# A change to a kernel

A Trainium2 kernel in raw Bass. Each change is traced through the code before it is run; then its result is given, and at the end why.

## The inputs

From the reference program:

~~~python
D_MODEL = 1024
BATCH = 1
SEQ = 512
DEPTH = 1
ROPE_THETA = 500000.0
NORM_EPS = 1e-6
BLOCK_Q = 128
MLA_HEADS = 8
MLA_NOPE_DIM = 64
MLA_ROPE_DIM = 32
MLA_QK_DIM = MLA_NOPE_DIM + MLA_ROPE_DIM
MLA_V_DIM = 64
MLA_Q_RANK = 384
MLA_KV_RANK = 256
MLA_WIDTH = MLA_HEADS * MLA_V_DIM
DIFF_HEADS = 4
DIFF_HEAD_DIM = 64
DIFF_V_DIM = 2 * DIFF_HEAD_DIM
DIFF_ROT_DIM = DIFF_HEAD_DIM // 4
DIFF_QK_WIDTH = DIFF_HEADS * 2 * DIFF_HEAD_DIM
DIFF_WIDTH = DIFF_HEADS * DIFF_V_DIM
N_BRANCHES = 2
IN_SIZES = (MLA_Q_RANK, MLA_KV_RANK, MLA_ROPE_DIM, DIFF_QK_WIDTH, DIFF_QK_WIDTH, DIFF_WIDTH, N_BRANCHES * D_MODEL)
IN_WIDTH = MLA_Q_RANK + MLA_KV_RANK + MLA_ROPE_DIM + 2 * DIFF_QK_WIDTH + DIFF_WIDTH + N_BRANCHES * D_MODEL
FFN_HIDDEN = ((-(-8 * D_MODEL // 3) + 255) // 256) * 256
CHUNK = 64
Q_BLOCK = 128
HEAD_DIM = 64
FOX_HEADS = 8
DSA_HEADS = 8
IDX_HEADS = 8
IDX_DIM = 32
TOPK_MAX = 256
ROPE_FRACTION = 4
D_FF = 2816
N_SUBLAYERS = 3
FOX_WIDTH = FOX_HEADS * HEAD_DIM
def setup_inputs(seed=0):
    out = dict(first_inputs(seed))
    for name, value in second_inputs(seed + 1).items():
        if name != "x":
            out[name + "_2"] = value
    return out
def setup_inputs(seed=0):
    import zlib
    import numpy as np
    out = dict(_drawn_inputs(seed))
    spreads = {}
    factors = {'norm_mix_g': 3.104,
     'b_gate': 3.25,
     'mla_q_norm_g': 8.0,
     'mla_kv_norm_g': 8.0,
     'diff_lambda_k1': 8.0,
     'diff_lambda_q2': 8.0,
     'diff_subln_g': 6.659,
     'norm_ffn_g': 4.01,
     'norm_final_g': 2.887,
     'ada_b_2': 3.695,
     'norm_g_2': 4.34,
     'fox_f_bias_2': 64.0,
     'fox_qk_g_2': 8.0,
     'dsa_qk_g_2': 8.0}
    for name, (base, spread) in spreads.items():
        noise = np.random.default_rng([zlib.crc32(name.encode()), seed]).standard_normal(out[name].shape)
        drawn = base * np.exp(spread * noise) if base else spread * noise
        out[name] = jnp.asarray(drawn.astype(out[name].dtype))
    for name, factor in factors.items():
        out[name] = (out[name] * factor).astype(out[name].dtype)
    return out
~~~

## The kernel

This version passes the check below. Parts that the changes do not touch are left out, as marked.

~~~python
from contextlib import ExitStack
import numpy as np
import concourse.bass as bass
from concourse import mybir
F32 = mybir.dt.float32
F32R = mybir.dt.float32r
I32 = mybir.dt.int32
BF16 = mybir.dt.bfloat16
ALU = mybir.AluOpType
ACT = mybir.ActivationFunctionType
AX = mybir.AxisListType.X
P = 128
S = 512
D = 1024
DT = D // P
FF = 2816
FT = FF // P
NB = S // P
EPS = 1e-6
# ... lines 20 to 27 left out
COLS = {}
# ... lines 29 to 33 left out
    COLS[_name] = (_at, _n)
    _at += _n
NCOLS = _at
SQUARES = ("ident", "ones", "halves", "rot_a", "rot_p", "rot_i", "rot_m", "causal", "chunked")
NSQ = len(SQUARES)
# ... lines 39 to 50 left out
def build(nc, wst, ada, xT, cols_d, squares_d, pos1_d, pos2_d, lams_d, out):
    ctx = ExitStack()
    with ctx:
        used_sems = {}
        def sem(name):
            if name not in used_sems:
                used_sems[name] = ctx.enter_context(nc.semaphore(name))
            return used_sems[name]
        region = ctx.enter_context(nc.sbuf_tensor("region", [P, 207 * KB // 4], F32))
        base = 0
        if nc.sbuf_base - 207 * KB > 0:
            base = nc.sbuf_base - 207 * KB
# ... lines 63 to 69 stand in the diff
        XH, XL = at("XH", 16, [P, DT, S], F32R), at("XL", 32, [P, DT, S], F32R)
        RAW = [at(f"RAW{j}", 48 + 4 * j, [P, 1024]) for j in range(3)]
        HI = [at(f"HI{j}", 60 + 4 * j, [P, 1024], F32R) for j in range(3)]
        LO = [at(f"LO{j}", 72 + 4 * j, [P, 1024], F32R) for j in range(3)]
        ADA = [at(f"ADA{j}", 84 + 4 * j, [P, 1024]) for j in range(2)]
        ACC = at("ACC", 92, [P, 1024])
        RB = at("RB", 96, [P, 2, S])
        SQ = at("SQ", 100, [P, 2, S])
        Y = at("Y", 104, [P, 2, S])
        T = at("T", 108, [P, 2, S])
        SQC = at("SQC", 112, [P, NSQ, P])
        CO = at("CO", 116.5, [P, NCOLS])
        MOD = at("MOD", 117.25, [P, 9 * DT])
        SM = at("SM", 117.625, [P, 96])
        IDENT_B, CAUSAL_B = at("IDENT_B", 206, [P, P], BF16), at("CAUSAL_B", 206.25, [P, P], BF16)
        SM2 = at("SM2", 206.5, [P, 48])
        A0 = 118
# ... lines 87 to 101 left out
        VM = at("VM", A0 + 28, [P, NB, S])
        KM = [at("KM0", A0 + 80, [P, 4, S]), at("KM1", A0, [P, 4, S])]
# ... lines 104 to 109 stand in the diff
        IQ, IK, DK2 = at("IQ", A0 + 48, [P, 2, S]), at("IK", A0 + 52, [P, S]), at("DK2", A0 + 54, [P, S])
        DVW = at("DVW", A0 + 56, [P, NB, 72])
# ... lines 112 to 130 left out
        SQV = {n: SQC[:, k, :] for k, n in enumerate(SQUARES)}
        def col(name, k=0, n=1, rows=slice(0, P)):
            a = COLS[name][0] + k
            return CO[rows, a:a + n]
        NMX, NBI, RSU, RIN = (SM[:, 4 * k:4 * k + 4] for k in range(4))
        LAM = SM[:, 16:24]
        SSD = SM[:, 24:40]
        RSD = SM[:, 40:56]
        M8 = SM[:, 56:64]
        GM = SM[:, 64:72]
        HG = SM[:, 72:80]
        PIH = SM[:, 80:81]
        EPSC = SM[:, 81:82]
        CND = SM[:, 88:96]
        FOXQ_G, DSAQ_G = SM[:, 82:83], SM[:, 83:84]
# ... lines 146 to 154 stand in the diff
        SPLIT_TB = np.cumsum([0] + [n[0] if n[4] is not None else 0 for n in NORMS]).tolist()
        def repeat(eng, times, body):
# ... lines 157 to 192 left out
        XA = {"out1": 0, "down1": DT, "down2": 2 * DT, "out2": 3 * DT, "down3": 4 * DT}
        OUT_T = [(OD, OTH1, OTL1, 4, 1), (OM, OTH1, OTL1, 0, 0), (OF, OTH2, OTL2, 0, 2), (OS, OTH2, OTL2, 4, 3)]
# ... lines 195 to 204 stand in the diff
                for j in range(3):
                    sp.wait_ge(sem("lo_ready"), 3 * i + j + 1)
                    sp.dma_start(RAW[j][:], wst[3 * i + (j + 3)]).then_inc(sem(f"raw{j}"), 16)
            repeat(sp, (NCH - 3) // 3, more)
            for n in range(3 + (NCH - 3) // 3 * 3, NCH):
                sp.wait_ge(sem("lo_ready"), n - 2)
                sp.dma_start(RAW[n % 3][:], wst[n]).then_inc(sem(f"raw{n % 3}"), 16)
            for t in range(DT):
                sp.wait_ge(sem("x_added"), XA["down3"] + t + 1)
                sp.dma_start(out[:, t, :], X[:, t, :]).then_inc(sem("stored"), 16)
            sp.wait_ge(sem("stored"), 16 * DT)
# ... lines 216 to 222 stand in the diff
                for j in range(2):
                    pool.wait_ge(sem("ada_added"), 2 * i + j + 1)
                    pool.dma_start(ADA[j][:], ada[2 * i + (j + 2)]).then_inc(sem(f"ada{j}"), 16)
            pool.wait_ge(sem("rotated"), 1)
            pool.wait_ge(sem("split_lo"), SPLIT_TB[3])
# ... lines 228 to 232 left out
            pool.dma_start(POS2[:].bitcast(I32), pos2_d.partition_broadcast(P)).then_inc(sem("pos_loaded"), 16)
# ... lines 234 to 238 left out
            def link(ins):
                pool_steps[0] += 1
                ins.then_inc(sem("f_link"), 1)
                pool.wait_ge(sem("f_link"), pool_steps[0])
# ... lines 243 to 250 left out
            for k, s in ((2, 1.0), (3, -1.0)):
                pool.tensor_scalar(FW[0:8, k, :], FW[0:8, a, :], s, None, ALU.mult).then_inc(sem("f_scaled"), 1)
# ... lines 253 to 256 left out
        def _(pe):
            mm = nc.tensor.matmul
# ... lines 259 to 264 left out
            def split_product(bank, w, blocks, tiles, moving, first=True, last=True, between={}):
                hi, lo = HI[w][:], LO[w][:]
# ... lines 267 to 280 left out
            def keep_warm(n):
                for _ in range(n):
                    mm(PS[:, 5, :], SQV["ident"], SQC[:, 0:4, :].rearrange("p n m -> p (n m)"), start=True,
                       stop=True)
            def norm(k):
                keep_warm(WARM[k][0])
# ... lines 287 to 305 stand in the diff
                if k:
                    pe.wait_ge(sem("normed"), NTB[k])
                for b in range(NB):
                    tok = slice(b * P, (b + 1) * P)
                    ins = nc.tensor.transpose(PS[:, 6, tok], RB[:, 1, tok], SQV["ident"])
                ins.then_inc(sem("rstd"), 1)
            def behind(k, n0, banks):
                ws = [chunk(n0 + g, 0, 0) for g in range(2)]
                for t in range(DT):
                    pe.wait_ge(sem("split_lo"), SPLIT_TB[k] + t + 1)
                    for g in range(2):
                        ins = split_product(PS[:, banks[g], :], ws[g], (t,), (t,), (XH, XL), first=t == 0,
                                            last=t == DT - 1)
                        if t == DT - 1:
                            used(ins)
            def rotate(q, src, perm, bank):
                mm(PS[:, bank, :], SQV[perm], src, start=True, stop=True).then_inc(sem("rot_mm"), 1)
# ... lines 323 to 348 left out
            def project_in2():
# ... lines 350 to 352 left out
                def spread(k):
# ... lines 354 to 357 left out
                    for b in range(NB):
                        tok = slice(b * P, (b + 1) * P)
                        ins = nc.tensor.transpose(PS[:, 4, tok], RB[:, q % 2, tok], SQV["ident"])
# ... lines 361 to 389 left out
                for j in range(IN2_STEPS):
# ... lines 391 to 399 left out
                        amid[4] = lambda: rotation(turning[0])
                    if j >= DOTS_FROM:
# ... lines 402 to 408 stand in the diff
                    if j == len(IN2):
                        pe.wait_ge(sem("in_copied"), e0 + len(IN2))
                        pe.wait_ge(sem("rot_read"), ROT_BASE["in2"] + len(ROT2))
                    if j >= len(IN2):
                        used(value_rows(j - len(IN2), w, amid))
                        continue
                    if j >= 3:
                        pe.wait_ge(sem("in_copied"), e0 + j - 2)
                    used(split_product(PS[:, j % 3, :], w, range(8), range(8), (XH, XL), between=amid))
# ... lines 418 to 474 left out
            def attention(a):
                at_ = ATT[a]
                n0 = FIRST["gates2"] + DT * (a - 2)
                def gate_blocks(u, part):
# ... lines 479 to 485 left out
                    ins = split_product(PS[:, 7, :], (n0 + u // 4) % 3, (b,), (b,), (XH, XL),
                                        first=b == 0, last=b == 7)
# ... lines 488 to 523 left out
            def turn(a):
                src, _, _, _, g = OUT_T[a]
# ... lines 526 to 566 left out
            def ffn(f, k):
                all_released()
                n0 = FIRST[f"up{f + 1}"]
                def three(i, tiles=3):
                    for j in range(tiles):
                        if not (isinstance(i, int) and i == 0):
                            pe.wait_ge(sem("hid"), 3 * i + (FT * f + j - 2))
                        if isinstance(i, int) and i == 0 and j == 0:
                            behind(k, n0, (0, 1))
                            continue
                        for g in range(2):
                            w = chunk(n0 + 2 * j + g, 6, i)
                            if f == 0 and j == 2 and g == 1 and tiles == 3:
                                ada_sum_loop(i)
                            used(split_product(PS[:, 2 * j + g, :], w, range(8), range(8), (XH, XL)))
                def ada_sum_loop(i):
                    pe.wait_ge(sem("ada_added"), 8 * i + 24)
                    pe.wait_ge(sem("mod"), i + 2)
                    for t in range(8):
                        ins = mm(PS[:, 7, t:t + 1], ACC[:, t * P:(t + 1) * P], SQV["ones"][:, 0:1],
                                 start=True, stop=True)
                    ins.then_inc(sem("ada_summed"), 1)
                three(0)
                with pe.Fori(1, 7) as i:
                    three(i)
                three(7, tiles=1)
                pe.wait_ge(sem("hid"), FT * f + FT - 2)
                released["hid"] += FT
                n0 = FIRST[f"down{f + 1}"]
                def two(i):
                    for j in range(2):
                        if not (isinstance(i, int) and i == 0):
                            pe.wait_ge(sem("x_added"), 2 * i + (XA[f"down{f + 1}"] + j - 1))
                        for g, blocks in enumerate(LAST_DOWN):
                            w = chunk(n0 + 3 * j + g, 6, i)
                            if isinstance(i, int) and i == 0 and j == 0:
                                pe.wait_ge(sem("hid_lo"), FT * f + 8 * g + blocks)
                            used(split_product(PS[:, 2 + j, :], w, range(blocks), range(8 * g, 8 * g + blocks),
                                               (HIDH, HIDL), first=g == 0, last=g == 2))
                two(0)
# ... lines 607 to 613 stand in the diff
            all_released()
            pe.wait_ge(sem("rotated"), len(ROT1))
            attention(0)
            pe.wait_ge(sem("onorm"), NU)
            pe.wait_ge(sem("split_lo"), SPLIT_TB[3])
# ... lines 619 to 641 left out
            out_proj(0, MH1, ML1)
            norm(3)
# ... lines 644 to 652 stand in the diff
            pe.wait_ge(sem("hnormed"), len(NRM2))
            pe.wait_ge(sem("dots_read"), NDOTS)
# ... lines 655 to 661 left out
            turn(3)
            pe.wait_ge(sem("turned_lo"), 16)
# ... lines 664 to 671 stand in the diff
            def split_hi(n0, step=0, i=0):
                n0 += 2
                if isinstance(i, int):
                    n0, step, i = n0 + step * i, 0, 0
                    if n0 >= NCH:
                        return
                if step == 0:
                    act.wait_ge(sem(f"raw{n0 % 3}"), 16 * (n0 // 3 + 1))
                    if n0 >= 3:
                        act.wait_ge(sem("chunk_used"), n0 - 2)
                else:
                    act.wait_ge(sem(f"raw{n0 % 3}"), (16 * step // 3) * i + 16 * (n0 // 3 + 1))
                    act.wait_ge(sem("chunk_used"), step * i + (n0 - 2))
                A(HI[n0 % 3][:], RAW[n0 % 3][:], ACT.Copy).then_inc(sem("hi_ready"), 1)
            def square(k, t, i=0):
                src = NORMS[k][1]
                if isinstance(i, int):
                    t, i = t + 2 * i, 0
                    if t >= 2:
                        act.wait_ge(sem("sum_added"), SAB[k] + t - 1)
                    elif k:
                        act.wait_ge(sem("sq_summed"), k)
# ... lines 694 to 700 stand in the diff
                g, oh = NORMS[k][3:5]
                act.wait_ge(sem("normed"), NTB[k] + t + 1)
                if isinstance(g, str):
                    A(oh[:, t, :], Y[:, t % 2, :], ACT.Copy).then_inc(sem("split_hi"), 1)
                else:
                    shift = 3 * g * DT + t
                    A(oh[:, t, :], Y[:, t % 2, :], ACT.Identity, bias=MOD[:, shift:shift + 1])\
                        .then_inc(sem("split_hi"), 1)
# ... lines 709 to 722 stand in the diff
                act.wait_ge(sem("angle"), k + 1)
                A(tab[:, 1, :], Y[:, 0, :], ACT.Sin).then_inc(sem("sin"), 1)
                A(Y[:, 1, :], Y[:, 0, :], ACT.Abs).then_inc(sem("absolute"), 1)
                act.wait_ge(sem("absolute"), k + 1)
                A(tab[:, 0, :], Y[:, 1, :], ACT.Sin, bias=PIH, scale=-1.0).then_inc(sem("table"), 1)
            def token_copies(n0, nchunks, dest, width):
                for j in range(nchunks):
                    split_hi(n0 + j)
                act.wait_ge(sem("chunk_used"), n0 + nchunks)
                for b in range(NB):
                    A(dest[:, b, :], PS[:, b, 0:width], ACT.Copy).then_inc(sem("v_copied"), 1)
# ... lines 734 to 754 left out
            def project_in2():
                n0 = FIRST["in2"]
                for j in range(IN2_STEPS):
# ... lines 758 to 765 left out
                    if j == FORGET_AT:
                        act.wait_ge(sem("f_z"), 1)
                        A(FW[0:8, 1, :], FW[0:8, 0, :], ACT.Abs).then_inc(sem("f_act"), 1)
                        act.wait_ge(sem("f_act"), 1)
                        A(FW[0:8, 2, :], FW[0:8, 1, :], ACT.Exp, scale=-1.0).then_inc(sem("f_act"), 1)
                        act.wait_ge(sem("f_act"), 2)
                        A(FW[0:8, 3, :], FW[0:8, 2, :], ACT.Ln, bias=1.0).then_inc(sem("f_act"), 1)
# ... lines 773 to 810 left out
            def attention(a):
                at_ = ATT[a]
                n0 = FIRST["gates2"] + DT * (a - 2)
                for u in range(NU + 2):
# ... lines 815 to 821 left out
                    if u >= 2:
# ... lines 823 to 827 left out
                        A(at_["PT"][v % 2][:, 0:n], PS[:, 3 + v % 2, 0:n], ACT.Copy).then_inc(sem("pt_copied"), 1)
# ... lines 829 to 841 left out
            def turn(a):
                src, oh, ol, f0, g = OUT_T[a]
                for f in range(4):
                    k = 4 * g + f
                    act.wait_ge(sem("turned"), k + 1)
                    A(oh[:, f0 + f, :], PS[:, 6 + k % 2, :], ACT.Copy,
                      scale=GM[:, 0:1] if a == 0 else 1.0).then_inc(sem("turned_hi"), 1)
            def merge(b):
                n0 = FIRST[f"merge{b + 1}"]
                def pair(i):
                    for j in range(2):
                        for g in range(2):
                            split_hi(n0 + 3 * j + g, 6, i)
                            act.wait_ge(sem("chunk_used"), 6 * i + (n0 + 3 * j + g + 1))
                            if b == 0:
                                bias = CO[:, bass.ds(COLS["b_gate"][0] + DT * g + j + 2 * i, 1)]
                            else:
                                bias = 0.0
                            if not (isinstance(i, int) and 8 * b + 2 * i + j == 0):
                                act.wait_ge(sem("merged"), 2 * i + (DT * b + j))
                            A(T[:, g, :], PS[:, 4 * j + g, :], ACT.Sigmoid, bias=bias).then_inc(sem("gate"), 1)
                        if isinstance(i, int) and j == 0:
                            turn(1)
                            turn(0)
                        split_hi(n0 + 3 * j + 2, 6, i)
                        act.wait_ge(sem("merged"), 2 * i + (8 * b + j + 1))
                        A((MH1, MH2)[b][:, bass.ds(2 * i + j, 1), :], Y[:, j:j + 1, :], ACT.Copy)\
                            .then_inc(sem("merged_hi"), 1)
                pair(0)
# ... lines 871 to 877 stand in the diff
                        act.wait_ge(sem("x_added"), XA[f"out{b + 1}"] + m)
                        square(k, m - 1)
                act.wait_ge(sem("x_added"), XA[f"out{b + 1}"] + DT)
                norm(k, first=DT - 1)
            def ffn(f):
                n0 = FIRST[f"up{f + 1}"]
                def three(i, tiles=3):
                    for j in range(tiles):
                        split_hi(n0 + 2 * j, 6, i)
                        if not (isinstance(i, int) and i == 0 and j == 0):
                            hidden(3 * i + (j - 1))
                        act.wait_ge(sem("chunk_used"), 6 * i + (n0 + 2 * j + 1))
                        A(SILU[j], PS[:, 2 * j, :], ACT.Silu).then_inc(sem("silu"), 1)
                        split_hi(n0 + 2 * j + 1, 6, i)
                def hidden(t):
                    act.wait_ge(sem("hid"), t + (FT * f + 1))
                    A(HIDH[:, bass.ds(t, 1), :], Y[:, 0:1, :], ACT.Copy).then_inc(sem("hid_hi"), 1)
                three(0)
                with act.Fori(1, 7) as i:
                    three(i)
                three(7, tiles=1)
                hidden(FT - 1)
                n0 = FIRST[f"down{f + 1}"]
                def two(i):
                    for j in range(2):
                        for g in range(3):
# ... lines 904 to 910 stand in the diff
                    table(3, TAB_I2)
                with act.Fori(1, 3) as i:
                    two(i)
# ... lines 914 to 931 stand in the diff
                split_hi(FIRST["uq"] + j)
                act.wait_ge(sem("chunk_used"), FIRST["uq"] + j + 1)
                for r in range(2):
                    m = 2 * j + r
                    if m < 4:
                        A(QM[0:64, 2 * m, :], PS[0:64, m, :], ACT.Copy, scale=MLA_SCALE).then_inc(sem("half_copied"), 1)
                        A(QM[0:64, 2 * m + 1, :], PS[64:128, m, :], ACT.Copy, scale=MLA_SCALE).then_inc(sem("proj_copied"), 1)
                    else:
                        A(Y[:, m - 4, :], PS[:, m, :], ACT.Copy, scale=MLA_SCALE).then_inc(sem("proj_copied"), 1)
            split_hi(FIRST["uk"])
            act.wait_ge(sem("chunk_used"), FIRST["uk"] + 1)
            for m in range(4):
                for r in range(2):
                    h = 2 * m + r
                    A(KM[h // 4][0:64, h % 4, :], PS[64 * r:64 * r + 64, m, :], ACT.Copy)\
# ... lines 947 to 950 left out
            A(RSD, SSD, ACT.Sqrt, bias=EPSC, scale=1.0 / P).then_inc(sem("diff_std"), 1)
            act.wait_ge(sem("g_sub_scaled"), 1)
# ... lines 953 to 959 stand in the diff
            attention(3)
# ... lines 961 to 964 left out
            ffn(2)
        @block.vector
        def _(v):
            V = nc.vector
            def split_lo(n0, step=0, i=0):
                n0 += 2
                if isinstance(i, int):
                    n0, step, i = n0 + step * i, 0, 0
                    if n0 >= NCH:
                        return
# ... lines 975 to 981 stand in the diff
            def add_square(k, t, i=0):
                if isinstance(i, int):
                    t, i = t + 2 * i, 0
                    if t:
                        v.wait_ge(sem("sum_added"), SAB[k] + t)
                else:
                    v.wait_ge(sem("sum_added"), 2 * i + (SAB[k] + t))
# ... lines 989 to 994 stand in the diff
                    v.wait_ge(sem("rstd"), k)
                V.tensor_copy(RB[:, 1, :].rearrange("p (b n) -> p b n", b=NB),
                              NR.unsqueeze(2).to_broadcast([P, NB, P])).then_inc(sem("expanded"), 1)
            def norm(k):
# ... lines 999 to 1022 stand in the diff
                if s > 0:
                    v.wait_ge(sem("split_hi"), s)
# ... lines 1025 to 1030 stand in the diff
                V.scalar_tensor_tensor(out=Y[:, t % 2, :], in0=src[:, t, :], scalar=scale, in1=PS[:, 6, :],
                                       op0=ALU.mult, op1=ALU.mult).then_inc(sem("normed"), 1)
            def lo(k, t):
                g, oh, ol = NORMS[k][3:]
                v.wait_ge(sem("split_hi"), SPLIT_TB[k] + t + 1)
                if not isinstance(g, str):
                    shift = 3 * g * DT + t
                    V.scalar_tensor_tensor(out=ol[:, t, :], in0=Y[:, t % 2, :], scalar=MOD[:, shift:shift + 1],
                                           in1=oh[:, t, :].bitcast(F32), op0=ALU.add, op1=ALU.subtract)\
                        .then_inc(sem("split_lo"), 1)
                    return
                V.tensor_tensor(ol[:, t, :], Y[:, t % 2, :], oh[:, t, :].bitcast(F32), ALU.subtract)\
                    .then_inc(sem("split_lo"), 1)
            steps = [0]
            def link(ins):
                steps[0] += 1
                ins.then_inc(sem("dve_link"), 1)
                v.wait_ge(sem("dve_link"), steps[0])
# ... lines 1049 to 1053 left out
            def angles(k, pos, freq):
                if k % 2:
                    v.wait_ge(sem("table"), k)
                link(V.tensor_scalar(Y[:, 1, :], pos, col(freq), None, ALU.mult))
                link(V.tensor_scalar(RB[:, 1, :], Y[:, 1, :], 1.0 / two_pi, MAGIC, ALU.mult, ALU.add))
                link(V.tensor_scalar(RB[:, 1, :], RB[:, 1, :], -MAGIC, None, ALU.add))
                for c in (C1, C2, C3):
                    link(V.scalar_tensor_tensor(out=Y[:, 1, :], in0=RB[:, 1, :], scalar=-c, in1=Y[:, 1, :],
                                                op0=ALU.mult, op1=ALU.add))
                V.tensor_scalar(Y[:, 0, :], Y[:, 1, :], 3.1415925, -3.1415925, ALU.min, ALU.max)\
                    .then_inc(sem("angle"), 1)
            def ada_piece(a0, step=0, i=0):
# ... lines 1066 to 1078 left out
                if kt == 0:
                    V.tensor_scalar(ACC[:], ADA[j][:], CND[:, 0:1], None, ALU.mult).then_inc(sem("ada_added"), 1)
# ... lines 1081 to 1092 left out
            def rope(q, bank, dst, tab, rows=slice(0, P), signal="rotated"):
                v.wait_ge(sem("rot_mm"), q + 1)
                ins = V.tensor_tensor(T[rows, 0, :], PS[rows, bank, :], tab[rows, 1, :], ALU.mult)
# ... lines 1096 to 1125 left out
                        v.wait_ge(sem("rstd"), k + 1)
                        scaled(k, j - first)
                        lo(k, j - first)
            def head_norm(k):
# ... lines 1130 to 1133 left out
                if t[0] in ("foxq", "foxk"):
                    dst = QF if t[0] == "foxq" else KF
                    g = FOXQ_G if t[0] == "foxq" else col("fox_g", 1)
                    for r in range(2):
                        rows = slice(64 * r, 64 * r + 64)
                        ins = V.scalar_tensor_tensor(
                            out=dst[0:64, 2 * t[1] + r, :], in0=R[rows, k % 4, :], scalar=g[rows, :],
                            in1=roots[rows, :], op0=ALU.mult, op1=ALU.mult)
                elif t[0] == "dsaq":
                    ins = V.scalar_tensor_tensor(out=t[1], in0=R[:, k % 4, :], scalar=DSAQ_G,
                                                 in1=roots, op0=ALU.mult, op1=ALU.mult)
                else:
                    ins = V.scalar_tensor_tensor(out=MISC[0:64, :], in0=MISC[0:64, :],
# ... lines 1147 to 1231 left out
            def attention(a):
                at_ = ATT[a]
                for u in range(NU + 3):
# ... lines 1235 to 1246 left out
                    if u >= 3:
# ... lines 1248 to 1256 left out
                        if a == 0:
                            dst = OD[:, i, (h // 2) * P:(h // 2 + 1) * P]
                            if h % 2:
                                ins = V.scalar_tensor_tensor(out=dst, in0=o, scalar=r, in1=dst, op0=ALU.mult,
# ... lines 1261 to 1267 left out
            def turn(a):
                src, oh, ol, f0, g = OUT_T[a]
                for f in range(4):
                    k = 4 * g + f
                    v.wait_ge(sem("turned_hi"), k + 1)
                    if a == 0:
                        ins = V.scalar_tensor_tensor(out=ol[:, f0 + f, :], in0=PS[:, 6 + k % 2, :], scalar=GM[:, 0:1],
                                                     in1=oh[:, f0 + f, :].bitcast(F32), op0=ALU.mult,
                                                     op1=ALU.subtract)
                    else:
                        ins = V.tensor_tensor(ol[:, f0 + f, :], PS[:, 6 + k % 2, :],
# ... lines 1279 to 1288 left out
            def merge(b):
                n0 = FIRST[f"merge{b + 1}"]
                mh, ml = ((MH1, ML1), (MH2, ML2))[b]
                def pair(i):
                    for j in range(2):
# ... lines 1294 to 1308 left out
                        V.tensor_tensor(Y[:, j, :], T[:, 0, :], T[:, 1, :], ALU.add).then_inc(sem("merged"), 1)
# ... lines 1310 to 1316 left out
            def merge_piece(i, j):
                kt = 2 * i + j
                if isinstance(i, int):
# ... lines 1320 to 1322 left out
                v.wait_ge(sem("ada_added"), kt)
                V.scalar_tensor_tensor(out=ACC[:], in0=ADA[j][:], scalar=CND[:, bass.ds(kt, 1)], in1=ACC[:],
# ... lines 1325 to 1331 stand in the diff
                for m in range(DT):
                    split_lo(n0 + m)
# ... lines 1334 to 1336 left out
                    if b == 0:
                        V.tensor_tensor(X[:, m, :], X[:, m, :], PS[:, m % 4, :], ALU.add)\
# ... lines 1339 to 1349 left out
            def ffn(f):
                n0 = FIRST[f"up{f + 1}"]
                def three(i, tiles=3):
                    for j in range(tiles):
# ... lines 1354 to 1356 left out
                        split_lo(n0 + 2 * j, 6, i)
# ... lines 1358 to 1360 left out
                        if earlier:
                            low(3 * i + (j - 1))
# ... lines 1363 to 1368 stand in the diff
                            ada_take(i + 2, loop=True)
                def multiply(i, j):
                    v.wait_ge(sem("chunk_used"), 6 * i + (n0 + 2 * j + 2))
                    v.wait_ge(sem("silu"), 3 * i + (FT * f + j + 1))
                    if not (isinstance(i, int) and FT * f + 3 * i + j == 0):
                        v.wait_ge(sem("hid_lo"), 3 * i + (FT * f + j))
                    V.tensor_tensor(Y[:, 0, :], SILU[j % 3], PS[:, 2 * (j % 3) + 1, :], ALU.mult)\
                        .then_inc(sem("hid"), 1)
                def low(t):
                    v.wait_ge(sem("hid_hi"), t + (FT * f + 1))
                    V.tensor_tensor(HIDL[:, bass.ds(t, 1), :], Y[:, 0:1, :], HIDH[:, bass.ds(t, 1), :].bitcast(F32),
                                    ALU.subtract).then_inc(sem("hid_lo"), 1)
# ... lines 1381 to 1385 left out
                low(FT - 1)
# ... lines 1387 to 1389 left out
                if f == 1:
                    v.wait_ge(sem("pos_loaded"), 32)
                    link(V.tensor_copy(POS2[:], POS2[:].bitcast(I32)))
# ... lines 1393 to 1399 stand in the diff
                            split_lo(n0 + 3 * j + g, 6, i)
                        v.wait_ge(sem("chunk_used"), 6 * i + (n0 + 3 * j + 3))
                        bank = PS[:, 2 + j:3 + j, :]
                        xt = X[:, bass.ds(2 * i + j, 1), :]
                        gate = (0, 2, 8)[f] * DT
                        if f == 0:
                            V.tensor_tensor(xt, xt, bank, ALU.add).then_inc(sem("x_added"), 1)
                        else:
                            V.scalar_tensor_tensor(out=xt, in0=bank,
# ... lines 1409 to 1415 stand in the diff
                with v.Fori(1, 3) as i:
# ... lines 1417 to 1454 stand in the diff
                split_lo(FIRST["dv1"] + j)
            v.wait_ge(sem("lam_exp"), 1)
            link(V.tensor_tensor(LAM[:, 4:5], LAM[:, 3:4], LAM[:, 2:3], ALU.subtract))
            link(V.tensor_scalar(LAM[:, 4:5], LAM[:, 4:5], -(0.8 - 0.6), None, ALU.add))
            attention(0)
            V.tensor_scalar(GM[:, 0:1], col("g_sub"), 1.0 - (0.8 - 0.6), None, ALU.mult)\
# ... lines 1461 to 1463 left out
            for r in range(2):
# ... lines 1465 to 1467 left out
                for h in range(4):
                    rows = slice(32 * h, 32 * h + 32)
                    ins = V.tensor_tensor(QM[64:96, 4 * r + h, :], T[rows, 0, :], T[rows, 1, :], ALU.add)
                ins.then_inc(sem("q_rotated"), 1)
                v.wait_ge(sem("q_rotated"), r + 1)
            split_lo(FIRST["uv"])
            attention(1)
            v.wait_ge(sem("g_sub_scaled"), 1)
# ... lines 1476 to 1482 stand in the diff
            project_in2()
            V.tensor_copy(MASK[0][:], SQV["chunked"]).then_inc(sem("selected"), 1)
            v.wait_ge(sem("scored"), NDOTS)
            for i in range(1, NB):
                d = BIAS[i][:, i * P:(i + 1) * P]
                link(V.tensor_tensor(d, d, SQV["chunked"], ALU.add))
# ... lines 1489 to 1552 left out
def _freq(rot, period):
    half = rot // 2
    f = (THETA ** (-np.arange(half) * 2.0 / rot)).astype(np.float32)
    col = np.zeros(P, np.float32)
# ... lines 1557 to 1575 left out
    for n, src in (("fox_g", a["fox_qk_g_2"][0]), ("dsa_g", a["dsa_qk_g_2"][0])):
# ... lines 1577 to 1591 left out
        for first, half in spans:
# ... lines 1593 to 1619 left out
~~~

## The check

Each version is built for the chip and then run in the instruction-level simulator with its race detector on. The run must end, and the outputs must be finite and agree with the reference within bounds. A version can fail by a data race, a semaphore race, a deadlock, NaN or inf, wrong values, a read of memory that it has not written, or a refusal by the build. The simulator fills memory that was never written with NaN and refuses most reads of bytes that still belong to an earlier tile.

## Change 1, to the kernel above

~~~diff
--- before.py
+++ after.py
@@ -63,7 +63,7 @@
         def at(name, kb, shape, dt=F32):
             return nc.alloc_sbuf_tensor_at(name, shape, dt, offset=base + int(kb * KB))
         PS = ctx.enter_context(nc.psum_tensor("PS", [P, 8, S], F32))
-        WARM = [(4, 1, 2), None, None, (1, 1, 2), (1, 1, 2), (1, 1, 2), (1, 1, 2), (1, 1, 2)]
+        WARM = [(4, 1, 2), None, None, (1, 1, 2), (1, 1, 1), (1, 1, 2), (1, 1, 2)]
         FV_BANKS = (0, 1, 2, 5)
         FORGET_AT = 9
         X = at("X", 0, [P, DT, S])
@@ -104,6 +104,7 @@
         OM = at("OM", A0 + 36, [P, NB, S])
         OTH1, OTL1 = at("OTH1", A0 + 60, [P, 8, S], F32R), at("OTL1", A0 + 12, [P, 8, S], F32R)
         MH1, ML1 = at("MH1", A0 + 28, [P, 8, S], F32R), at("ML1", A0 + 44, [P, 8, S], F32R)
+        LAMS = at("LAMS", A0 + 44, [P, S])
         QF, KF = at("QF", A0, [P, 8, S]), at("KF", A0 + 16, [P, 8, S])
         VF = at("VF", A0 + 32, [P, NB, S])
         DQ2 = at("DQ2", A0 + 40, [P, 4, S])
@@ -146,9 +147,15 @@
         NSTD, NR = SM2[:, 0:4], SM2[:, 4:8]
         HSTD = [SM2[:, 8 + 8 * k:16 + 8 * k] for k in range(2)]
         HR = [SM2[:, 24 + 8 * k:32 + 8 * k] for k in range(2)]
+        SM3 = at("SM3", 206.6875, [P, 24])
+        FSTD, FR, FV = SM3[:, 0:8], SM3[:, 8:16], SM3[:, 16:24]
+        G_BOTH = SM2[:, 40:48]
+        EPS2C = SM[:, 84:85]
+        S_X, S_XG = PS[:, 7, 8:12], PS[:, 7, 12:16]
+        SUM_G = T[:, 0, :]
         NORMS = [
             (DT, X, D, "g_mix", XH, XL), (3, LATQ, QR, "g_q", LQH, LQL), (2, LATK, KVR, "g_kv", LKH, LKL),
-            (DT, X, D, "g_ffn", XH, XL), (DT, X, D, "g_final", None, None),
+            (DT, X, D, "g_ffn", XH, XL),
             (DT, X, D, 0, XH, XL), (DT, X, D, 1, XH, XL), (DT, X, D, 2, XH, XL)]
         NTB = np.cumsum([0] + [n[0] for n in NORMS]).tolist()
         SAB = np.cumsum([0] + [n[0] - 1 for n in NORMS]).tolist()
@@ -195,10 +202,10 @@
         block = ctx.enter_context(nc.Block())
         @block.sync
         def _(sp):
+            sp.dma_start(CO[:], cols_d).then_inc(sem("columns_loaded"), 16)
             for t in range(4):
                 sp.dma_start(X[:, 2 * t:2 * t + 2, :], xT[:, 2 * t:2 * t + 2, :]).then_inc(sem(f"x_loaded{t}"), 16)
-            sp.dma_start(CO[:], cols_d).then_inc(sem("consts_loaded"), 16)
-            sp.dma_start(SQC[:], squares_d).then_inc(sem("consts_loaded"), 16)
+            sp.dma_start(SQC[:], squares_d).then_inc(sem("squares_loaded"), 16)
             for j in range(3):
                 sp.dma_start(RAW[j][:], wst[j]).then_inc(sem(f"raw{j}"), 16)
             def more(i):
@@ -216,7 +223,7 @@
         @block.gpsimd
         def _(pool):
             pool.dma_start(T[:, 0, :].bitcast(I32), pos1_d.partition_broadcast(P)).then_inc(sem("pos_loaded"), 16)
-            pool.dma_start(SQ[:, 0, 0:256], lams_d.partition_broadcast(P)).then_inc(sem("lams_loaded"), 16)
+            pool.dma_start(LAMS[:, 0:256], lams_d.partition_broadcast(P)).then_inc(sem("lams_loaded"), 16)
             for j in range(2):
                 pool.dma_start(ADA[j][:], ada[j]).then_inc(sem(f"ada{j}"), 16)
             def ada_more(i):
@@ -287,19 +294,34 @@
                 norm_sums(k)
                 keep_warm(WARM[k][1])
                 norm_spread(k)
+                if k == 4:
+                    pe.wait_ge(sem("final_expanded"), 1)
+                    for b in range(NB):
+                        tok = slice(b * P, (b + 1) * P)
+                        ins = nc.tensor.transpose(PS[:, 7, tok], RB[:, 0, tok], SQV["ident"])
+                    ins.then_inc(sem("final_spread"), 1)
                 keep_warm(WARM[k][2])
             def norm_sums(k):
                 nt = NORMS[k][0]
                 pe.wait_ge(sem("sum_added"), SAB[k + 1])
                 if k:
                     pe.wait_ge(sem("stds"), k)
+                if k == 5:
+                    pe.wait_ge(sem("finished"), DT)
                 for b in range(NB):
                     mm(PS[:, 7, 8 + b:9 + b], RB[:, 0, b * P:(b + 1) * P], SQV["ones"][:, 0:1],
                        start=b == 0, stop=False)
                 pe.wait_ge(sem("squared"), NTB[k + 1])
                 for b in range(NB):
                     ins = mm(PS[:, 7, 8 + b:9 + b], SQ[:, (nt - 1) % 2, b * P:(b + 1) * P],
-                             SQV["ones"][:, 0:1], start=False, stop=b == NB - 1)
+                             SQV["ones"][:, 0:1], start=False, stop=b == NB - 1 and k != 4)
+                if k == 4:
+                    pe.wait_ge(sem("g_squared"), DT)
+                    pe.wait_ge(sem("g_sum_added"), DT)
+                    for b in range(NB):
+                        for n, src in enumerate((SUM_G, Y[:, 1, :])):
+                            ins = mm(PS[:, 7, 12 + b:13 + b], src[:, b * P:(b + 1) * P], SQV["ones"][:, 0:1],
+                                     start=False, stop=n == 1 and b == NB - 1)
                 ins.then_inc(sem("sq_summed"), 1)
             def norm_spread(k):
                 pe.wait_ge(sem("expanded"), k + 1)
@@ -402,7 +424,7 @@
                         for r, b in enumerate((0, 3, 6)):
                             amid[b] = lambda r=r: index_scores(3 * (j - DOTS_FROM) + r)
                     if j == 0:
-                        behind(6, n0, (0, 1))
+                        behind(5, n0, (0, 1))
                     if j < 2:
                         continue
                     w = chunk(n0 + j, 0, 0)
@@ -607,7 +629,7 @@
                 with pe.Fori(1, 4) as i:
                     two(i)
                 released["x_added"] += DT
-            pe.wait_ge(sem("consts_loaded"), 32)
+            pe.wait_ge(sem("squares_loaded"), 16)
             norm(0)
             project_in1()
             token_major(FIRST["dv1"], 4, 2, 512, (XH, XL))
@@ -644,9 +666,8 @@
             ada_sum(1, 7)
             ffn(0, 3)
             norm(4)
+            ffn(1, 4)
             norm(5)
-            ffn(1, 5)
-            norm(6)
             project_in2()
             all_released()
             pe.wait_ge(sem("hstd"), len(NRM2))
@@ -664,8 +685,8 @@
             branch2()
             pe.wait_ge(sem("merged_lo"), 16)
             out_proj(1, MH2, ML2)
-            norm(7)
-            ffn(2, 7)
+            norm(6)
+            ffn(2, 6)
         @block.scalar
         def _(act):
             A = nc.scalar.activation
@@ -694,7 +715,19 @@
                 else:
                     act.wait_ge(sem("sum_added"), 2 * i + (SAB[k] + t - 1))
                 A(SQ[:, t % 2:t % 2 + 1, :], src[:, bass.ds(2 * i + t, 1), :], ACT.Square).then_inc(sem("squared"), 1)
+            def square_g(t, i=0):
+                if isinstance(i, int):
+                    t, i = t + 2 * i, 0
+                if not isinstance(i, int) or t >= 2:
+                    act.wait_ge(sem("g_sum_added"), 2 * i + t)
+                A(Y[:, t % 2:t % 2 + 1, :], X[:, bass.ds(2 * i + t, 1), :], ACT.Square,
+                  scale=CO[:, bass.ds(2 * i + (COLS["g_final"][0] + t), 1)]).then_inc(sem("g_squared"), 1)
             def stds(k):
+                if k == 4:
+                    act.wait_ge(sem("fused_sums"), 2)
+                    A(FSTD[:, 0:4], FV[:, 0:4], ACT.Sqrt, bias=EPS2C, scale=1.0 / D).then_inc(sem("fused_std"), 1)
+                    A(FSTD[:, 4:8], FV[:, 4:8], ACT.Sqrt, bias=EPSC, scale=1.0 / D).then_inc(sem("stds"), 1)
+                    return
                 act.wait_ge(sem("sq_summed"), k + 1)
                 A(NSTD, PS[:, 7, 8:12], ACT.Sqrt, bias=EPSC, scale=1.0 / NORMS[k][2]).then_inc(sem("stds"), 1)
             def high(k, t):
@@ -709,14 +742,10 @@
             def norm(k, first=0):
                 nt, src, width, g, oh, ol = NORMS[k]
                 for t in range(first, nt):
-                    if k == 0 and t % 2 == 0:
-                        act.wait_ge(sem(f"x_loaded{t // 2}"), 16)
-                    if k == 5:
-                        act.wait_ge(sem("normed"), NTB[5] - DT + t + 1)
                     square(k, t)
+                    if k == 4:
+                        square_g(t)
                 stds(k)
-                if oh is None:
-                    return
                 for t in range(nt):
                     high(k, t)
             def table(k, tab):
@@ -871,7 +900,7 @@
                 with act.Fori(1, 4) as i:
                     pair(i)
             def out_proj(b):
-                k = (3, 7)[b]
+                k = (3, 6)[b]
                 for m in range(DT):
                     split_hi(FIRST[f"out{b + 1}"] + m)
                     if m:
@@ -904,7 +933,11 @@
                             split_hi(n0 + 3 * j + g, 6, i)
                         if f < 2 and not (isinstance(i, int) and i == 0 and j == 0):
                             act.wait_ge(sem("x_added"), 2 * i + (XA[f"down{f + 1}"] + j))
-                            square((4, 6)[f], j - 1, i)
+                            square(4 + f, j - 1, i)
+                            if f == 0:
+                                square_g(j - 1, i)
+                if f == 0:
+                    act.wait_ge(sem("hid_lo"), FT)
                 two(0)
                 if f == 1:
                     table(2, TAB_A2)
@@ -914,18 +947,22 @@
                 two(3)
                 if f < 2:
                     act.wait_ge(sem("x_added"), XA[f"down{f + 1}"] + DT)
-                    norm((4, 6)[f], first=DT - 1)
-            split_hi(-2)
-            split_hi(-1)
+                    norm(4 + f, first=DT - 1)
             act.wait_ge(sem("eps_set"), 1)
-            act.wait_ge(sem("lams_used"), 1)
-            norm(0)
-            act.wait_ge(sem("consts_loaded"), 32)
+            act.wait_ge(sem("columns_loaded"), 16)
             A(CND, col("cond", 0, DT), ACT.Silu).then_inc(sem("cond_ready"), 1)
             table(0, TAB_A1)
             table(1, TAB_P1)
+            for t in range(DT):
+                if t % 2 == 0:
+                    act.wait_ge(sem(f"x_loaded{t // 2}"), 16)
+                square(0, t)
+            split_hi(-2)
+            split_hi(-1)
+            norm(0, first=DT)
             project_in1()
             token_copies(FIRST["dv1"], 4, DV, 512)
+            act.wait_ge(sem("lams_used"), 2)
             A(LAM[:, 2:4], LAM[:, 0:2], ACT.Exp).then_inc(sem("lam_exp"), 1)
             attention(0)
             for j in range(3):
@@ -953,7 +990,6 @@
             merge(0)
             out_proj(0)
             ffn(0)
-            norm(5)
             ffn(1)
             project_in2()
             attention(2)
@@ -975,7 +1011,19 @@
                 v.wait_ge(sem("hi_ready"), n0 + 1 if step == 0 else step * i + (n0 + 1))
                 V.tensor_tensor(LO[n0 % 3][:], RAW[n0 % 3][:], HI[n0 % 3][:].bitcast(F32), ALU.subtract)\
                     .then_inc(sem("lo_ready"), 1)
+            def add_square_g(t, i=0):
+                if isinstance(i, int):
+                    t, i = t + 2 * i, 0
+                v.wait_ge(sem("g_sum_added"), 2 * i + t + 1)
+                v.wait_ge(sem("g_squared"), 2 * i + (t + 1))
+                V.tensor_tensor(SUM_G, SUM_G, Y[:, t % 2, :], ALU.add).then_inc(sem("g_sum_added"), 1)
+            def finish(t):
+                v.wait_ge(sem("final_spread"), 1)
+                V.scalar_tensor_tensor(out=X[:, t, :], in0=X[:, t, :], scalar=col("g_final", t),
+                                       in1=PS[:, 7, :], op0=ALU.mult, op1=ALU.mult).then_inc(sem("finished"), 1)
             def clear_sum(k):
+                if k == 5:
+                    v.wait_ge(sem("final_spread"), 1)
                 if k:
                     v.wait_ge(sem("sq_summed"), k)
                 link(V.memset(RB[:, 0, :], 0.0))
@@ -989,6 +1037,19 @@
                 v.wait_ge(sem("squared"), 2 * i + (NTB[k] + t + 1))
                 V.tensor_tensor(RB[:, 0, :], RB[:, 0, :], SQ[:, t % 2, :], ALU.add).then_inc(sem("sum_added"), 1)
             def roots_of(k):
+                if k == 4:
+                    v.wait_ge(sem("sq_summed"), 5)
+                    V.tensor_copy(FV[:, 4:8], S_X).then_inc(sem("fused_sums"), 1)
+                    v.wait_ge(sem("fused_sums"), 1)
+                    V.scalar_tensor_tensor(out=FV[:, 0:4], in0=FV[:, 4:8], scalar=EPS, in1=S_XG, op0=ALU.mult,
+                                           op1=ALU.add).then_inc(sem("fused_sums"), 1)
+                    v.wait_ge(sem("stds"), 5)
+                    link(V.reciprocal(FR, FSTD))
+                    v.wait_ge(sem("rstd"), 4)
+                    for n, name in ((0, "expanded"), (4, "final_expanded")):
+                        V.tensor_copy(RB[:, 0 if n else 1, :].rearrange("p (b n) -> p b n", b=NB),
+                                      FR[:, n:n + 4].unsqueeze(2).to_broadcast([P, NB, P])).then_inc(sem(name), 1)
+                    return
                 v.wait_ge(sem("stds"), k + 1)
                 link(V.reciprocal(NR, NSTD))
                 if k:
@@ -999,24 +1060,12 @@
                 nt, src, width, g, oh, ol = NORMS[k]
                 roots_of(k)
                 v.wait_ge(sem("rstd"), k + 1)
-                if k == 4:
-                    clear_sum(5)
                 for t in range(nt):
-                    if oh is None:
-                        V.scalar_tensor_tensor(out=src[:, t, :], in0=src[:, t, :], scalar=col(g, t),
-                                               in1=PS[:, 6, :], op0=ALU.mult, op1=ALU.mult)\
-                            .then_inc(sem("normed"), 1)
-                        if t:
-                            add_square(5, t - 1)
-                        continue
                     scaled(k, t)
                     if t >= 1:
                         lo(k, t - 1)
-                if oh is not None:
-                    lo(k, nt - 1)
-                    v.wait_ge(sem("split_lo"), SPLIT_TB[k + 1])
-                else:
-                    v.wait_ge(sem("normed"), NTB[k + 1])
+                lo(k, nt - 1)
+                v.wait_ge(sem("split_lo"), SPLIT_TB[k + 1])
             def scaled(k, t):
                 nt, src, width, g, oh, ol = NORMS[k]
                 s = SPLIT_TB[k] + t - 1
@@ -1025,6 +1074,8 @@
                     v.wait_ge(sem("split_lo"), s)
                 if isinstance(g, str):
                     scale = col(g, t)
+                elif k == 4:
+                    scale = G_BOTH[:, t:t + 1]
                 else:
                     gain = (3 * g + 1) * DT + t
                     scale = MOD[:, gain:gain + 1]
@@ -1325,7 +1376,7 @@
                                        op0=ALU.mult, op1=ALU.add).then_inc(sem("ada_added"), 1)
             def out_proj(b):
                 n0 = FIRST[f"out{b + 1}"]
-                k = (3, 7)[b]
+                k = (3, 6)[b]
                 clear_sum(k)
                 if b == 0:
                     ada_take(0, bank=5)
@@ -1363,6 +1414,9 @@
                         if f == 0 and tiles == 3 and j < 2:
                             ada_piece(18 + 4 * j, 8, i)
                         split_lo(n0 + 2 * j + 1, 6, i)
+                        if f == 1 and isinstance(i, int) and i == 0:
+                            for t in range(3 * j, min(3 * j + 3, DT)):
+                                finish(t)
                         if f == 0 and tiles == 3 and j < 2:
                             ada_piece(19 + 4 * j, 8, i)
                         if f == 0 and tiles == 3 and j == 2:
@@ -1393,7 +1447,10 @@
                     v.wait_ge(sem("hid_lo"), 2 * FT)
                     angles(2, POS2[:], "freq_a")
                 if f < 2:
-                    clear_sum((4, 6)[f])
+                    clear_sum(4 + f)
+                if f == 0:
+                    v.wait_ge(sem("hid_lo"), FT)
+                    V.memset(SUM_G, 0.0).then_inc(sem("g_sum_added"), 1)
                 def two(i):
                     for j in range(2):
                         for g in range(3):
@@ -1409,7 +1466,9 @@
                                                    scalar=MOD[:, bass.ds(2 * i + (gate + j), 1)], in1=xt,
                                                    op0=ALU.mult, op1=ALU.add).then_inc(sem("x_added"), 1)
                         if f < 2 and not (isinstance(i, int) and i == 0 and j == 0):
-                            add_square((4, 6)[f], j - 1, i)
+                            add_square(4 + f, j - 1, i)
+                            if f == 0:
+                                add_square_g(j - 1, i)
                 two(0)
                 if f == 1:
                     angles(3, POS2[:], "freq_i")
@@ -1417,38 +1476,41 @@
                     two(i)
                 two(3)
                 if f < 2:
-                    norm((4, 6)[f])
+                    norm(4 + f)
             def modulation():
                 v.wait_ge(sem("mod"), 9)
                 for s in range(3):
                     c = MOD[:, (3 * s + 1) * DT:(3 * s + 2) * DT]
                     link(V.tensor_scalar(c, c, 1.0, None, ALU.add))
                     link(V.tensor_tensor(c, c, col("g2", s * DT, DT), ALU.mult))
+                link(V.tensor_tensor(G_BOTH, MOD[:, DT:2 * DT], col("g_final", 0, DT), ALU.mult))
                 for s in (0, 2):
                     c = MOD[:, (3 * s + 2) * DT:(3 * s + 3) * DT]
                     link(V.tensor_scalar(c, c, 0.5, None, ALU.mult))
             link(V.memset(PIH, float(np.pi / 2)))
+            link(V.memset(EPS2C, EPS * EPS))
             V.memset(EPSC, EPS).then_inc(sem("eps_set"), 1)
+            clear_sum(0)
             v.wait_ge(sem("pos_loaded"), 16)
-            v.wait_ge(sem("consts_loaded"), 32)
+            v.wait_ge(sem("columns_loaded"), 16)
+            link(V.tensor_copy(T[:, 0, :], T[:, 0, :].bitcast(I32)))
+            angles(0, T[:, 0, :], "freq_a")
+            angles(1, T[:, 0, :], "freq_p")
             v.wait_ge(sem("lams_loaded"), 16)
             for j in range(2):
-                link(V.tensor_tensor(SQ[:, 1, 64 * j:64 * j + 64], SQ[:, 0, 128 * j:128 * j + 64],
-                                     SQ[:, 0, 128 * j + 64:128 * j + 128], ALU.mult))
-                V.tensor_reduce(LAM[:, j:j + 1], SQ[:, 1, 64 * j:64 * j + 64], AX, ALU.add)\
-                    .then_inc(sem("lams_used" if j else "lam_half"), 1)
+                link(V.tensor_tensor(LAMS[:, 256 + 64 * j:320 + 64 * j], LAMS[:, 128 * j:128 * j + 64],
+                                     LAMS[:, 128 * j + 64:128 * j + 128], ALU.mult))
+                V.tensor_reduce(LAM[:, j:j + 1], LAMS[:, 256 + 64 * j:320 + 64 * j], AX, ALU.add)\
+                    .then_inc(sem("lams_used"), 1)
+            for t in range(DT - 1):
+                add_square(0, t)
             split_lo(-2)
             split_lo(-1)
-            clear_sum(0)
-            for t in range(DT - 1):
-                add_square(0, t)
+            v.wait_ge(sem("table"), 2)
             norm(0)
-            link(V.tensor_copy(T[:, 0, :], T[:, 0, :].bitcast(I32)))
+            v.wait_ge(sem("squares_loaded"), 16)
             link(V.tensor_copy(IDENT_B[:], SQV["ident"]))
             link(V.tensor_copy(CAUSAL_B[:], SQV["causal"]))
-            angles(0, T[:, 0, :], "freq_a")
-            angles(1, T[:, 0, :], "freq_p")
-            v.wait_ge(sem("table"), 2)
             v.wait_ge(sem("cond_ready"), 1)
             project_in1()
             for j in range(4):
@@ -1476,7 +1538,6 @@
             merge(0)
             out_proj(0)
             ffn(0)
-            norm(5)
             ffn(1)
             link(V.tensor_scalar(FOXQ_G, col("fox_g", 0), 0.125, None, ALU.mult))
             link(V.tensor_scalar(DSAQ_G, col("dsa_g", 0), 0.125, None, ALU.mult))
~~~

### Trace

1. Hunks in order.
- WARM drops to 7 entries.
- LAMS is placed at A0+44 (2 KiB).
- SM3, FSTD, FR, FV, G_BOTH, EPS2C, S_X, S_XG (PS bank 7, columns 8:16) and SUM_G (T[:,0]) are named; NORMS loses "g_final".
- sync: CO is loaded first on columns_loaded, SQC on squares_loaded. pool: lams go to LAMS.
- PE: norm(4) gains a transpose into bank 7 and two sums into columns 12:16; norm(5) waits finished; norms are renumbered.
- ACT: square_g writes Y, stds(4) takes two roots, the start is reordered.
- DVE: add_square_g, finish, a k==4 branch of roots_of, G_BOTH, a reordered start; norm(5) after ffn(0) is gone.

2. Algebra. With r1 = 1/sqrt(Sx/D+eps), the second norm of x·g·r1 has total root 1/sqrt(Sxg/D + eps·(Sx/D+eps)). The code forms FV[0:4] = EPS·S_X + S_XG, divides by D through `scale=1.0 / D`, and adds `bias=EPS2C` = EPS². That equals the needed value. FR[0:4] goes to "expanded" (the modulated norm) and FR[4:8], which is r1, to "final_expanded" for finish. G_BOTH multiplies MOD[:, 8:16], after +1 and g2, by g_final; the old gain for g=0 was (0+1)*DT = 8. The indices agree.

3. Space. SM2 has 48 floats, 192 bytes, from 206.5 KiB, so it ends at 206.6875; SM3 adds 96 bytes and ends at 206.78, under 207. In SM2, HR[1] ends at 40 and G_BOTH is 40:48. In SM, columns 82 and 83 are the two G constants and CND starts at 88, so 84 is free among the printed names.

4. Counts. NORMS tile counts are 8,3,2,8,8,8,8, so NTB = SPLIT_TB = 0,8,11,13,21,29,37,45, and SAB = 0,7,9,10,17,24,31,38. Calls: ffn(0,3), norm(4), ffn(1,4), norm(5), behind(5), norm(6), ffn(2,6); DVE and ACT use 4+f and (3,6). All three engines agree. A left-out index cannot be checked here.

5. Start-up: can ACT and DVE block each other? ACT waits eps_set, columns_loaded, then table(0) on angle 1. DVE sets eps, clears RB[:,0], waits pos_loaded and columns, runs angles(0); angles(1) waits table 1. Then the lams, then add_square 0..6. ACT square(0,t) for t=2 waits sum_added 1, for t=7 waits 6; add_square(5) supplies 6 after squared 6. Then split_hi(-2), (-1) feed split_lo. stds(0) waits sq_summed 1, from PE after sum_added 7 and squared 8. No cycle.

6. Start-up buffers. norm(0) writes Y, which ACT's table(1) reads: `v.wait_ge(sem("table"), 2)` stands before norm(0). RB[:,1] is used by angles under link before roots_of overwrites it. SQ no longer holds lams, so early squares are free. The LAM exponent now waits lams_used 2, and both reductions increment it. SQC is read on DVE only after squares_loaded 16; PE waits the same before norm(0). CO readers wait columns_loaded.

7. LAMS: does anything write A0+44..46 before DVE is done? XH is outside the area, and projection copies follow norm(0), which follows the lams in DVE order. TAB_A1 and TAB_P1 have left-out addresses, so overlap with them cannot be judged; nothing printed shows one.

8. ffn(0) down, T and Y. Do old readers of Y remain when square_g(0) writes Y[:,0]? The last is low(21), and ACT waits hid_lo 22 before two(0). DVE waits the same before the memset of SUM_G, which raises g_sum_added to 1. add_square_g(t) waits t+1 and leaves t+2.
- t=0 (i=0, j=1): waits g_sum_added 1, g_squared 1.
- Middle, i=2, j=0: argument -1, slot (-1)%2=1, effective t=3. square_g waits 2·2-1=3, left by add_square_g(1), the last reader of Y[:,1]. Column COLS+3 matches.
- Last: two(3) gives t=5 and 6; norm(4, first=7) gives t=7, waiting 7, left by add_square_g(5).
PE waits g_squared 8 and g_sum_added 8 (after t=6), then adds SUM_G and Y[:,1]. Eight tiles are counted once each.

9. Does DVE wait on ACT in reverse? At step m DVE adds X[m], then waits squared for m-1; ACT issues that after x_added m, already done. The step's split_hi work precedes the chunk_used wait. It advances.

10. PSUM bits in bank 7. The first S_X matmul has start=True and clears the bank's bits over all quadrants, as the Trainium skill's page on PSUM states for first_mm. Columns 12:16 have clear bits, so n=0 overwrites and n=1 adds. No second start occurs inside. DVE copies S_X and S_XG after sq_summed 5, when PE writes only bank 5 (warm-up).

11. Bank 7 reuse. The final transposes wait final_expanded, which follows stds 5, fused_sums 2 and hence both DVE reads. RB[:,0] is rewritten after sq_summed 5, so PE has read it; RB[:,1] after rstd 4. clear_sum(5) waits final_spread. The first bank-6 transposes need expanded 5 and normed 21, both reachable, and DVE issues both copies before waiting rstd 5, so no circular wait.

12. stds 5 hangs on the second Sqrt only, while the reciprocal reads both halves. The skill gives ScalarE's queue as strict FIFO, so the first root is finished too.

13. finish. It waits final_spread and writes X[t] in ffn(1) three(0): 0..2, 3..5, 6..7, eight tiles. Earlier X readers: ACT squares ended before stds 5; scaled(4) precedes on DVE, and norm(4) ends with DVE's wait on split_lo 29, which lo(4, 7) raises behind every scaled(4). Bank 7 is idle in ffn(1), since ada_sum_loop is for f == 0 and products use 0..5. Does the down RMW of X see finish's data? DVE's `v.wait_ge(sem("hid_lo"), 2 * FT)` awaits its own later work on a FIFO engine. PE's next write of bank 7 waits finished 8. One PSUM operand per instruction is legal.

14. Is G_BOTH, and MOD, ready before norm(4)? The modulation() call is left out. The removed norm(5) already read MOD straight after ffn(0) with no call between, and ffn ends with norm(4+f). So the call precedes or lies inside ffn(0); the gaps before the down part are the plausible place. Its exact line is not printed.

15. X semantics: down2 adds onto the finished X, as the old in-place norm gave. norm(4) writes XH/XL after the up products are consumed (hid waits), as norm at the end of f=1 does.

16. Weighing: no fault found in the printed lines. The riskiest new access is finish's in-place write of X against the later adds, closed by the hid_lo 2*FT wait. Residual risk is LAMS placement and the hidden modulation call. The forecast is a pass.

Verdict before the run: it passes the check (chance of passing: 85 in 100).

### Result

The version passed the check.

## Why change 1 passed

A near version deadlocked:

~~~text
DeadlockException: Deadlock detected!
simulate(): machine quiescent with 40 timeline(s) still parked — deadlock:
  core 0 I-10896: parked on SemWait { wait: SyncWait { sync_type: semaphore, id: 156, ant_name: Some("g_sum_added"), wait_mode: sem_ge_reg, wait_value: None, wait_reg: Some("DVE_tmp_10880") }, receive_overhead_ns: 11 }
  core 0 I-12838: parked on SemWait { wait: SyncWait { sync_type: semaphore, id: 109, ant_name: Some("lo_ready"), wait_mode: sem_ge_reg, wait_value: None, wait_reg: Some("SP_tmp_172") }, receive_overhead_ns: 0 }
[cut]
~~~

From that version to this one:

~~~diff
--- before.py
+++ after.py
@@ -1015,6 +1015,5 @@
                 if isinstance(i, int):
                     t, i = t + 2 * i, 0
-                if not isinstance(i, int) or t:
-                    v.wait_ge(sem("g_sum_added"), 2 * i + t + 1)
+                v.wait_ge(sem("g_sum_added"), 2 * i + t + 1)
                 v.wait_ge(sem("g_squared"), 2 * i + (t + 1))
                 V.tensor_tensor(SUM_G, SUM_G, Y[:, t % 2, :], ALU.add).then_inc(sem("g_sum_added"), 1)
@@ -1452,5 +1451,5 @@
                 if f == 0:
                     v.wait_ge(sem("hid_lo"), FT)
-                    link(V.memset(SUM_G, 0.0))
+                    V.memset(SUM_G, 0.0).then_inc(sem("g_sum_added"), 1)
                 def two(i):
                     for j in range(2):
~~~

The place that could most easily have broken is the count of g_sum_added. In the passing version `V.memset(SUM_G, 0.0).then_inc(sem("g_sum_added"), 1)` raises it to 1. Each add_square_g(t) then waits t+1 and leaves t+2. The square_g guard follows the same count: from tile 2 on it waits t, which add_square_g(t-2) leaves. After tile 6 the value is 8, the DT that PE waits for.

The near version used `link(V.memset(SUM_G, 0.0))`, which does not raise g_sum_added, and skipped the wait only for the static t = 0. Add 0 left 1. In the loop's first trip, i=1 and j=0, the argument is -1, so the register wait asks for 2·1-1+1 = 2, while only 1 had been counted. The only increments of g_sum_added printed there are DVE's own adds, queued behind that wait.

That fits I-10896, parked on g_sum_added with a DVE register. I-12838, sync's wait on lo_ready, is likely a consequence, since DVE makes lo_ready. The deciding rule comes from the code: a wait must be reachable from increments that are not themselves queued behind it.

The trace in hindsight. The forecast was right. Step 8 decided it: recounted, the memset gives 1, tile 0 waits 1, tile 3's square waits 3 (left by add 1), tile 7's waits 7 (left by add 5), and the sum ends at 8. Steps 2, 4 and 5 recount correctly as well.

One inference rests on a FIFO queue. Step 12's "so the first root is finished too" takes completion from a FIFO queue, and step 13's "FIFO engine" argument leans the same way; in both, a wait on the increment of a later instruction of that engine stands between, while the skill's VectorE page reports stale same-engine reads between two consecutive instructions with no semaphore, so its measurement does not reach either pair. The simulator accepted both places; the chip is not run.

Steps 7 and 14 rested on left-out lines (table addresses, the modulation call); the pass settles both for the simulator.

To carry over. When a running sum's semaphore is counted in a partly unrolled loop, check whether the initial clear increments it, and compute the first register-valued wait against the increments issued before it.
